# A change to a kernel

A Trainium2 kernel in Tile. Each change is traced through the code before it is run; then its result is given, and at the end why.

## The inputs

From the reference program:

~~~python
D_MODEL = 1024
BATCH = 1
SEQ = 2048
DEPTH = 1
CHUNK = 64
D_POOL = D_MODEL // 2
POOL_WINDOWS = (2, 4, 8, 16)
N_POOL_GROUPS = len(POOL_WINDOWS)
POOL_GROUP_DIM = D_POOL // N_POOL_GROUPS
D_ATTN = D_MODEL - D_POOL
N_HEADS = 8
HEAD_DIM = D_ATTN // N_HEADS
LEFT_CHUNKS = 8
BAND = LEFT_CHUNKS + 1
REL_MAX = 128
REL_MIN = CHUNK - 1
N_REL = REL_MIN + REL_MAX + 1
D_FF = 4 * D_MODEL
D_IN = D_POOL + 3 * D_ATTN
N_MOD = 6
ALPHA = (2.0 * DEPTH) ** 0.25
BETA = (8.0 * DEPTH) ** -0.25
LN_EPS = 1e-5
MASK_VALUE = -1e30
kernel_name = "hybrid_pool_chunkattn_deepnorm_adaln"
_drawn_inputs = setup_inputs
def setup_inputs(seed: int = 0) -> dict:
    key = jax.random.key(seed)
    ks = jax.random.split(key, 16)
    f32 = jnp.float32
    nrm = lambda k, shape, s: jax.random.normal(k, shape, f32) * s
    return {
        "x": nrm(ks[0], (BATCH, SEQ, D_MODEL), 1.0),
        "c": nrm(ks[1], (BATCH, D_MODEL), 1.0),
        "w_ada": nrm(ks[2], (DEPTH, D_MODEL, N_MOD * D_MODEL), 0.1 * D_MODEL ** -0.5),
        "b_ada": nrm(ks[3], (DEPTH, N_MOD * D_MODEL), 0.02),
        "w_in": nrm(ks[4], (DEPTH, D_MODEL, D_IN), D_MODEL ** -0.5),
        "w_pool": nrm(ks[5], (DEPTH, N_POOL_GROUPS, POOL_GROUP_DIM, POOL_GROUP_DIM), POOL_GROUP_DIM ** -0.5),
        "pool_scale": 1.0 + nrm(ks[6], (DEPTH, D_POOL), 0.1),
        "rel_bias": nrm(ks[7], (DEPTH, N_HEADS, N_REL), 0.1),
        "w_out": nrm(ks[8], (DEPTH, D_MODEL, D_MODEL), BETA * D_MODEL ** -0.5),
        "ln1_g": 1.0 + nrm(ks[9], (DEPTH, D_MODEL), 0.02),
        "ln1_b": nrm(ks[10], (DEPTH, D_MODEL), 0.02),
        "w_ff1": nrm(ks[11], (DEPTH, D_MODEL, D_FF), D_MODEL ** -0.5),
        "w_ff2": nrm(ks[12], (DEPTH, D_FF, D_MODEL), BETA * D_FF ** -0.5),
        "ln2_g": 1.0 + nrm(ks[13], (DEPTH, D_MODEL), 0.02),
        "ln2_b": nrm(ks[14], (DEPTH, D_MODEL), 0.02),
    }
def setup_inputs(seed=0):
    import zlib
    import numpy as np
    out = dict(_drawn_inputs(seed))
    spreads = {}
    factors = {'rel_bias': 8.0, 'ln1_g': 2.735, 'ln1_b': 2.763, 'ln2_g': 2.75, 'ln2_b': 2.873}
    for name, (base, spread) in spreads.items():
        noise = np.random.default_rng([zlib.crc32(name.encode()), seed]).standard_normal(out[name].shape)
        drawn = base * np.exp(spread * noise) if base else spread * noise
        out[name] = __import__('jax').numpy.asarray(drawn.astype(out[name].dtype))
    for name, factor in factors.items():
        out[name] = (out[name] * factor).astype(out[name].dtype)
    return out
~~~

## The kernel

This version passes the check below. Parts that the changes do not touch are left out, as marked.

~~~python
from contextlib import ExitStack
import concourse.bass as bass
import concourse.tile as tile
from concourse import mybir
from concourse._compat import with_exitstack
from concourse.masks import make_identity
F32 = mybir.dt.float32
F32R = mybir.dt.float32r
AF = mybir.ActivationFunctionType
ALU = mybir.AluOpType
T, D, H, DH, NF = 2048, 1024, 8, 64, 4096
ALPHA = 2.0 ** 0.25
EPS = 1e-5
WINDOWS = (2, 4, 8, 16)
BIG = 1e30
V_C, V_SH1, V_SC1, V_SH2, V_SC2, V_G, V_B, V_PS, V_CNT = 0, 8, 16, 24, 32, 40, 48, 56, 60
NV = 60 + 64
@with_exitstack
def trunk_layer(ctx: ExitStack, tc: tile.TileContext, xT, x, wada1, wada2, vecs, rows, win, wpT, wout,
                bias, w1, w2, out):
    nc = tc.nc
    PS, DR = bass.MemoryType.PSUM, bass.MemoryType.DRAM
    ctx.enter_context(tc.manual_schedule())
    const = ctx.enter_context(tc.tile_pool(name="const", bufs=1))
    stream = ctx.enter_context(tc.tile_pool(name="stream", bufs=1))
    dram = ctx.enter_context(tc.tile_pool(name="scratch", bufs=1, space=DR))
    yS = [dram.tile([8, 128, 8, 128], F32, name=f"yS{i}") for i in range(2)]
    kS = [dram.tile([64, 2, 512], F32R, name=f"kS{i}") for i in range(8)]
    vS = [dram.tile([128, 4, 2, 128], F32R, name=f"vS{i}") for i in range(4)]
    woS = dram.tile([4, 128, 1024], F32, name="woS")
    gS = [dram.tile([1, 1024], F32, name=f"gS{i}") for i in range(2)]
    hS = dram.tile([128, 8, 1024], F32, name="hS")
    xS = [dram.tile([1024, 1024], F32, name=f"xS{i}") for i in range(2)]
    ident = const.tile([128, 128], F32, name="ident")
    make_identity(nc, ident)
    ones = const.tile([128, 1], F32, name="ones")
    nc.vector.memset(ones, 1.0)
    mhalf = const.tile([128, 1], F32, name="mhalf")
    nc.gpsimd.memset(mhalf, -0.5)
    vec = const.tile([128, NV], F32, name="vec")
    nc.sync.dma_start(vec, vecs)
    mod1 = const.tile([128, 8, 2], F32, name="mod1")
    mods = const.tile([128, 2, 8], F32, name="mods")
    uh = const.tile([128, 4, 16], F32, name="uh")
    nc.gpsimd.memset(uh, 0.0)
    small = ctx.enter_context(tc.tile_pool(name="small", bufs=2))
    def split(hl_h, hl_l, src, low):
        nc.scalar.copy(hl_h, src)
        low.tensor_sub(hl_l, src, hl_h.bitcast(F32))
    class Stream:
        def __init__(self):
            self.items, self.raw, self.hl = [], {}, {}
            self.n_dma = self.n_split = 0
        def add(self, src, low, mul=None, dst=None):
            self.items.append((src, low, mul, dst))
            return len(self.items) - 1
        def dma_to(self, i):
            while self.n_dma <= min(i, len(self.items) - 1):
                r = stream.tile([128, 1024], F32, name="raw", tag="raw", bufs=2)
                nc.sync.dma_start(r, self.items[self.n_dma][0])
                self.raw[self.n_dma] = r
                self.n_dma += 1
        def split_to(self, i):
            for _ in self.split_some(i):
                pass
        def split_some(self, i):
            while self.n_split <= min(i, len(self.items) - 1):
# ... lines 68 to 74 left out
                hl = dst() if dst else stream.tile([128, 2, 1024], F32R, name="hl", tag="hl", bufs=3)
# ... lines 76 to 79 left out
                self.dma_to(j + 2)
        def get(self, i, ahead=2):
            if ahead is not None:
                self.split_to(i + ahead)
            return self.hl.pop(i)
    st = Stream()
    FIRST = ("A0", "V0", "U0")
    ORDER = [["A1", "U1", "A2", "V1", "A3", "U2", "A4", "V2", "A5", "U3", "A6", "V3", "A7"],
# ... lines 88 to 90 left out
    for hf in range(2):
        for name in ORDER[hf]:
            a_items[hf, name] = st.add(win[where[name[0]] + int(name[1])], nc.gpsimd)
    late = {}
    yi = [st.add(yS[t // 8][t % 8].rearrange("p k c -> p (k c)"), nc.vector) for t in range(16)]
# ... lines 96 to 102 left out
                def mul(r, n=n):
                    r3 = r.rearrange("p (k c) -> p k c", k=2)
                    nc.vector.tensor_mul(r3, r3, late["g2"][:, None, n * 512:n * 512 + 512].to_broadcast([128, 2, 512]))
# ... lines 106 to 108 left out
    bigp = tc.tile_pool(name="big", bufs=1, side="right")
    big = bigp.__enter__()
    hT = big.tile([128, 2, 8, 1024], F32R, name="hT", tag="big")
    e = small.tile([128, 8], F32, name="e")
    cs = const.tile([128, 8], F32, name="cs")
# ... lines 114 to 119 left out
    psA = tc.tile_pool(name="psA", bufs=1, space=PS)
    pp = psA.__enter__()
    def dbank():
        return pp.tile([128, 512], F32, name="d", tag="d", bufs=3)
    def wide(tag):
        return pp.tile([128, 1024], F32, name=tag, tag=tag, bufs=1)
    adap = tc.tile_pool(name="ada", bufs=1)
    ada = adap.__enter__()
    NF0 = len(FIRST)
    wf = ada.tile([128, 2, 8, NF0, 128], F32R, name="wf")
    s0 = wide("S")
    first = {(0, 0): s0[:, 0:512], (0, 1): s0[:, 512:1024], (1, 0): dbank(), (1, 1): dbank(), (2, 0): dbank(),
             (2, 1): pp.tile([128, 512], F32, name="pv", tag="pv", bufs=1)}
    ld = {}
    def load0(k):
        wr = ada.tile([128, NF0, 128], F32, name="wr", bufs=3)
        for j, name in enumerate(FIRST):
            nc.sync.dma_start(wr[:, j, :], win[where[name[0]] + int(name[1]), :, k * 128:k * 128 + 128])
        sc = ada.tile([128, 8, 128], F32, name="sc", bufs=3)
        nc.sync.dma_start(sc, wada1[8 + k])
        sh = ada.tile([128, 8, 128], F32, name="sh", bufs=3)
        nc.sync.dma_start(sh, wada1[k])
        xk = ada.tile([128, 1024], F32, name="xk", bufs=3)
        nc.sync.dma_start(xk, xT[k, :, 0:1024])
        ld[k] = (wr, sh, sc, xk)
    def low0(k):
        nc.vector.tensor_sub(hT[:, 1, k, :], ld[k][3], hT[:, 0, k, :].bitcast(F32))
    def dense0(k):
        for c in range(NF0):
            for tb in range(2):
                for i, (a, b) in enumerate(((0, 0), (1, 0), (0, 1))):
                    nc.tensor.matmul(first[c, tb], wf[:, a, k, c, :], hT[:, b, k, tb * 512:tb * 512 + 512],
                                     start=(k == 0 and i == 0), stop=(k == 7 and i == 2))
    def early0(k):
        wr, sh, sc, xk = ld[k]
        nc.gpsimd.tensor_mul(sc, sc, cs[:, :, None].to_broadcast([128, 8, 128]))
        split(wf[:, 0, k], wf[:, 1, k], wr, nc.gpsimd)
# ... lines 157 to 159 left out
    for k in range(8):
# ... lines 161 to 163 left out
        ac = ada.tile([128, 3, 128], F32, name="ac", bufs=2)
# ... lines 165 to 172 left out
        nc.tensor.matmul(pm[:, 0:1], ac[:, 1, :], ones, start=False, stop=True)
        nc.tensor.matmul(pm[:, 1:2], ac[:, 2, :], ones, start=True, stop=True)
        if k:
            low0(k - 1)
            dense0(k - 1)
        if k < 7:
            early0(k + 1)
        nc.vector.tensor_add(mod1[:, k, :], pm[:, 0:2], v1[:, k, :])
        nc.scalar.activation(xk, xk, AF.Identity, bias=mod1[:, k, 0:1], scale=mod1[:, k, 1:2])
        nc.scalar.copy(hT[:, 0, k, :], xk)
    low0(7)
    st.split_to(1)
    dense0(7)
    adap.__exit__(None, None, None)
    attnp = tc.tile_pool(name="attn", bufs=1)
    ap = attnp.__enter__()
    later, clock = [], [0]
    def after(n, f):
        later.append((clock[0] + n, f))
    def tick(n=1):
        clock[0] += n
        while later and later[0][0] <= clock[0]:
            later.pop(0)[1]()
    def flush():
        while later:
            later.pop(0)[1]()
    def xr_tile():
        return ap.tile([128, 512], F32, name="xr", tag="xr", bufs=4)
    def h_pieces(tb):
        c0, cols = 1024 + tb * 512, slice(tb * 512, tb * 512 + 512)
        rs = {}
        def load(k):
            rs[k] = xr_tile()
            nc.sync.dma_start(rs[k], xT[k, :, c0:c0 + 512])
        for k in range(4):
            load(k)
        yield
        for k in range(8):
            r = rs.pop(k)
            nc.gpsimd.tensor_scalar(r, r, mod1[:, k, 1:2], mod1[:, k, 0:1], op0=ALU.mult, op1=ALU.add)
            split(hT[:, 0, k, cols], hT[:, 1, k, cols], r, nc.vector)
            if k + 4 < 8:
                load(k + 4)
            yield
    Qt, Kt, Vt = {}, {}, {}
    def alloc(hf, kind, idx):
        if kind == "A":
            Qt[hf, idx] = ap.tile([128, 1024], F32R, name="q", bufs=2)
            Kt[hf, idx] = kk = ap.tile([128, 2, 1536], F32R, name="k", bufs=2)
            if hf:
                for s in range(2):
                    nc.sync.dma_start(kk[64 * s:64 * s + 64, :, 0:512].bitcast(F32), kS[idx].bitcast(F32))
        elif kind == "V":
            Vt[hf, idx] = vv = ap.tile([128, 12, 2, 128], F32R, name="v", bufs=2)
            if hf:
                nc.sync.dma_start(vv[:, 0:4].bitcast(F32), vS[idx].bitcast(F32))
    def evac(hf, kind, idx, tb, ps, bank):
        cols = slice(tb * 512, tb * 512 + 512)
        if kind == "A":
            q, kk = Qt[hf, idx], Kt[hf, idx]
            kc = slice(512 + tb * 512, 1024 + tb * 512)
            nc.scalar.activation(q[0:64, cols], ps[0:64], AF.Copy, scale=-0.125)
            nc.scalar.copy(kk[64:128, 0, kc], ps[64:128])
            yield
            nc.vector.scalar_tensor_tensor(q[64:128, cols], ps[0:64], -0.125, q[0:64, cols].bitcast(F32),
                                           op0=ALU.mult, op1=ALU.subtract)
            yield
            nc.vector.tensor_sub(kk[64:128, 1, kc], ps[64:128], kk[64:128, 0, kc].bitcast(F32))
            def copy():
                nc.sync.dma_start(kk[0:64, :, kc].bitcast(F32), kk[64:128, :, kc].bitcast(F32))
                if hf == 0 and tb == 1:
                    nc.sync.dma_start(kS[idx].bitcast(F32), kk[64:128, :, kc].bitcast(F32))
            after(12, copy)
        elif kind == "V":
            vv = Vt[hf, idx]
            vt = ap.tile([128, 512], F32, name="vt", bufs=1)
            nc.scalar.copy(vt, ps)
            for _ in range(6):
                yield
            pt = bank()
            for j in range(4):
                nc.tensor.transpose(pt[:, j * 128:j * 128 + 128], vt[:, j * 128:j * 128 + 128], ident)
            o = vv[:, 4 + tb * 4:8 + tb * 4]
            src = pt.rearrange("p (j h d) -> p j h d", j=4, h=2)
            nc.scalar.copy(o[:, :, :, 0:64], src)
            nc.vector.tensor_sub(o[:, :, :, 64:128], src, o[:, :, :, 0:64].bitcast(F32))
            if hf == 0 and tb == 1:
                after(12, lambda: nc.sync.dma_start(vS[idx].bitcast(F32), o.bitcast(F32)))
        else:
            wd = WINDOWS[idx]
            u = ap.tile([128, 528], F32, name="u", bufs=1)
            nc.scalar.copy(u[:, 16:528], ps)
            nc.gpsimd.tensor_copy(u[:, 0:16], uh[:, idx, :])
            nc.gpsimd.tensor_copy(uh[:, idx, :], u[:, 512:528])
            ws = [ap.tile([128, 528], F32, name=f"ws{i}", bufs=1) for i in range(2)]
            cur, lo, sh, i = u, 0, 1, 0
            while sh < wd:
                lo += sh
                nc.gpsimd.tensor_add(ws[i][:, lo:528], cur[:, lo:528], cur[:, lo - sh:528 - sh])
                cur, i, sh = ws[i], 1 - i, 2 * sh
                for _ in range(3):
                    yield
            pl = ws[i][:, 16:528]
            for _ in range(20 - 3 * (idx + 1)):
                yield
            if hf == 0 and tb == 0:
                nc.vector.tensor_mul(cur[:, 16:32], cur[:, 16:32], vec[:, V_CNT + 16 * idx:V_CNT + 16 * idx + 16])
            nc.vector.scalar_tensor_tensor(pl, cur[:, 16:528], 1.0 / wd, u[:, 16:528], op0=ALU.mult,
                                           op1=ALU.subtract)
            after(12, lambda: nc.sync.dma_start(
                yS[hf][tb * 4:tb * 4 + 4, :, idx, :].rearrange("t p c -> p t c"),
                pl.rearrange("p (t c) -> p t c", t=4)))
    def run(g):
        for _ in g:
            pass
    done, pend = set(), []
    def both(c, name):
        for tb in range(2):
            yield from evac(0, name[0], int(name[1]), tb, first[c, tb], dbank)
    for c, name in enumerate(FIRST):
        alloc(0, name[0], int(name[1]))
        g = both(c, name)
        pend.append((g, (0, name)))
    scored, valued = [0], [0]
    def finish_evacs(n=1):
        for p in list(pend):
            if next(p[0], "end") == "end":
                pend.remove(p)
                if p[1]:
                    done.add(p[1])
    def dense():
        for hf in range(2):
            for name in ORDER[hf]:
                kind, idx = name[0], int(name[1])
                while (kind == "A" and scored[0] < 8 * (hf * 8 + idx - 1)) or (
                        kind == "V" and valued[0] < 16 * (hf * 4 + idx - 1)):
                    yield "blocked"
                prep = st.split_some(a_items[hf, name] + 2)
                w = st.get(a_items[hf, name], None).rearrange("p a (k c) -> p a k c", k=8)
                alloc(hf, kind, idx)
                for tb in range(2):
                    side = None
                    if (hf, name) in ((0, "A7"), (1, "A0")) and tb != hf:
                        side = h_pieces(hf)
                        next(side)
                    ps = dbank()
                    n = 0
                    for k in range(8):
                        if side and tb == 0:
                            next(side, None)
                        for a, b in ((0, 0), (0, 1), (1, 0)):
                            nc.tensor.matmul(ps, w[:, a, k, :], hT[:, b, k, tb * 512:tb * 512 + 512],
                                             start=(n == 0), stop=(n == 23))
                            n += 1
                            yield
                        if tb == 0 and k in (2, 4, 6):
                            next(prep, None)
                        if side and tb == 1:
                            next(side, None)
                    pend.append((evac(hf, kind, idx, tb, ps, dbank), (hf, name) if tb else None))
                run(prep)
    dn = dense()
    def step(n):
        for i in range(n):
            tick()
            finish_evacs()
            got = next(dn, "end")
            if got == "end":
                while pend:
                    finish_evacs()
                tick(n)
                next(wop, None)
                return 0
            if got == "blocked":
                return n - i
        return 0
    def ensure(hf, name):
        while (hf, name) not in done:
            step(1)
    def extras():
        xa_tile = lambda: ap.tile([128, 1024], F32, name="xa", tag="xa", bufs=1)
        jobs = []
        def ada_job(v, what, k, n, box):
            def load():
                box[k, n] = xr_tile()
                c = v * 1024 + n * 512
                nc.sync.dma_start(box[k, n], wada2[k, :, c:c + 512])
            def work():
                if (k, n) == (0, 0):
                    box["xa"] = xa_tile()
                xa, r = box["xa"][:, n * 512:n * 512 + 512], box.pop((k, n))
                if k == 0:
                    nc.vector.tensor_scalar(xa, r, cs[:, 0:1], None, op0=ALU.mult)
                else:
                    nc.vector.scalar_tensor_tensor(xa, r, cs[:, k:k + 1], xa, op0=ALU.mult, op1=ALU.add)
            return load, work
        def row_job(gi, n, box):
            def load():
                box["b", n] = xr_tile()
                nc.sync.dma_start(box["b", n][0:1, :], rows[gi:gi + 1, n * 512:n * 512 + 512])
            def work():
                ps, xa = dbank(), box["xa"][:, n * 512:n * 512 + 512]
                nc.tensor.matmul(ps[0:1, :], ones, xa, start=True, stop=True)
                nc.vector.scalar_tensor_tensor(xa[0:1], ps[0:1, :], 1.0, box.pop(("b", n))[0:1, :], op0=ALU.add,
                                               op1=ALU.add)
                after(8, lambda: nc.sync.dma_start(gS[gi][:, n * 512:n * 512 + 512], xa[0:1]))
            return load, work
        def col_job(m, vb, box):
            def work():
                ps, xa = dbank(), box["xa"]
                for j in range(8):
                    nc.tensor.matmul(ps[:, j:j + 1], xa[:, j * 128:j * 128 + 128], ones, start=True, stop=True)
                nc.vector.scalar_tensor_tensor(mods[:, m, :], ps[:, 0:8], float(m), vec[:, vb:vb + 8],
                                               op0=ALU.add, op1=ALU.add)
            return (lambda: None), work
        def pool_job(g, n, box):
            def load():
                box[g, n] = xr_tile()
                nc.sync.dma_start(box[g, n], wout[g, :, n * 512:n * 512 + 512])
                if n == 0:
                    box["wp", g] = ap.tile([128, 128], F32, name="wp", bufs=2)
                    nc.sync.dma_start(box["wp", g], wpT[g])
            def work():
                if n == 0:
                    box["o"] = xa_tile()
                r = box.pop((g, n))
                nc.gpsimd.tensor_scalar(r, r, vec[:, V_PS + g:V_PS + g + 1], 1.0, op0=ALU.mult, op1=ALU.mult)
                ps, o = dbank(), box["o"][:, n * 512:n * 512 + 512]
                nc.tensor.matmul(ps, box["wp", g], r, start=True, stop=True)
                nc.scalar.copy(o, ps)
                after(8, lambda: nc.sync.dma_start(woS[g, :, n * 512:n * 512 + 512], o))
            return load, work
        for v, what in enumerate(("g1", "sh2", "sc2", "g2")):
            box = {}
            for k in range(8):
                for n in range(2):
                    jobs.append(ada_job(v, what, k, n, box))
            if what[0] == "g":
                for n in range(2):
                    jobs.append(row_job(0 if what == "g1" else 1, n, box))
            else:
                jobs.append(col_job(0 if what == "sh2" else 1, V_SH2 if what == "sh2" else V_SC2, box))
        box = {}
        for g in range(4):
            for n in range(2):
                jobs.append(pool_job(g, n, box))
        for i in range(len(jobs) + 2):
            if i < len(jobs):
                jobs[i][0]()
            if i >= 2:
                jobs[i - 2][1]()
            yield
    ex = extras()
    units = [(hf, h, i) for hf in range(2) for h in range(8) for i in range(8)]
    PTt = ap.tile([128, 2, 6, 256], F32R, name="PT")
    for a in range(2):
        nc.gpsimd.memset(PTt[:, a, 5, 0:128].bitcast(F32), 0.0)
        nc.gpsimd.memset(PTt[:, a, 0, 128:256].bitcast(F32), 0.0)
    biases, P, ysb = {}, {}, {}
    def load_bias(hf, h):
        b = ap.tile([128, 640], F32, name="bias", bufs=2)
        nc.sync.dma_start(b, bias[h])
        biases[hf, h] = b
    def prepare_bias(hf, h):
        b = biases[hf, h]
        nc.gpsimd.tensor_scalar(b, b, -1.0, 1.0, op0=ALU.mult, op1=ALU.mult)
        nc.gpsimd.memset(b[0:64, 576:640], BIG)
        nc.gpsimd.memset(b[64:128, 0:64], BIG)
    def scores(n):
        hf, h, i = units[n]
# ... lines 443 to 445 left out
        S = pp.tile([128, 1024], F32, name="S", tag="S", bufs=1)
        np_ = 2 if w > 512 else 1
        wp = w // np_
# ... lines 449 to 453 left out
        s = ap.tile([128, 640], F32, name="s", bufs=4)
        m = small.tile([128, 2], F32, name="m", bufs=4)
# ... lines 456 to 461 left out
    def normalise(n):
        s, m, nk = P[n]
        nc.vector.reciprocal(m[:, 1:2], m[:, 1:2])
        nc.gpsimd.tensor_scalar(s[:, 0:nk * 128], s[:, 0:nk * 128], m[:, 1:2], 1.0, op0=ALU.mult, op1=ALU.mult)
    def transposes(n):
        hf, h, i = units[n]
        s, m, nk = P.pop(n)
        e = i % 2
        t = pp.tile([128, 1024], F32, name="T", tag="T", bufs=1)
        for j in range(nk):
            nc.tensor.transpose(t[:, j * 128:j * 128 + 128], s[:, j * 128:j * 128 + 128], ident)
        return t, e, nk
    def probs(t, e, nk):
        lo = e + 5 - nk
        src = t[:, 0:nk * 128].rearrange("p (j q) -> p j q", j=nk)
        oh = PTt[:, 0, lo:lo + nk, e * 128:e * 128 + 128]
        ol = PTt[:, 1, lo:lo + nk, e * 128:e * 128 + 128]
        nc.scalar.copy(oh, src)
        nc.vector.tensor_sub(ol, src, oh.bitcast(F32))
    def values(n):
        hf, h, i = units[n]
        gi = hf * 8 + i
        lo = 4 - min(gi, 4)
        pv = pp.tile([128, 256], F32, name="pv", tag="pv", bufs=1)
# ... lines 486 to 493 left out
    def combine(n, pv):
        hf, h, i = units[n]
        if i == 0:
            ysb[hf, h] = ap.tile([64, 1024], F32, name="y", bufs=1)
        yl = ap.tile([64, 256], F32, name="yl", bufs=1)
        y = ysb[hf, h]
        nc.scalar.copy(yl, pv[64:128])
        nc.vector.tensor_add(y[:, i * 128:i * 128 + 256], pv[0:64], yl)
        if i == 6:
            def store():
                nc.sync.dma_start(yS[hf][:, (h % 2) * 64:(h % 2) * 64 + 64, 4 + h // 2, :].rearrange("t p c -> p t c"),
                                  y.rearrange("p (t c) -> p t c", t=8))
            after(12, store)
    def wo_pieces():
        run(ex)
        wo = big.tile([128, 2, 8, 1024], F32R, name="wo", tag="big")
        box["wo"] = wo
        r1 = ap.tile([128, 1024], F32, name="xa", tag="xa", bufs=1)
        nc.sync.dma_start(r1, gS[0].to_broadcast([128, 1024]))
        rs = {}
        def load(i):
            k, n = divmod(i, 2)
            rs[i] = xr_tile()
            nc.sync.dma_start(rs[i], (woS[k] if k < 4 else wout[k])[:, n * 512:n * 512 + 512])
        for i in range(4):
            load(i)
        yield
        for i in range(16):
            k, n = divmod(i, 2)
            r, cols = rs.pop(i), slice(n * 512, n * 512 + 512)
            nc.vector.tensor_mul(r, r, r1[:, cols])
            split(wo[:, 0, k, cols], wo[:, 1, k, cols], r, nc.vector if n else nc.gpsimd)
            if i + 4 < 16:
                load(i + 4)
            if n:
                yield
    box = {}
    wop = wo_pieces()
    NU = len(units)
    QUOTA = [(15 * 48) / 64.0, (14 * 48) / 61.0]
# ... lines 534 to 537 left out
    LA = 3
    debt = 0.0
    for n in range(-LA, NU + 2):
        m = n + LA
        if m < NU:
            hf, h, i = units[m]
            if i == 0:
                ensure(hf, f"A{h}")
                flush()
            if i == 3 and m + 5 < NU:
                load_bias(*units[m + 5][:2])
            if i == 5 and m + 3 < NU:
                prepare_bias(*units[m + 3][:2])
            scores(m)
            scored[0] = m + 1
        if 0 <= m - 1 < NU:
            normalise(m - 1)
        if n < 0:
            step(4)
            continue
        debt += QUOTA[0 if n < 64 else 1]
        quota = min(int(debt), 16)
        debt -= quota
        debt += step(quota // 2)
        t = transposes(n) if n < NU else None
        pv = None
        if 2 <= n and n % 2 == 0:
            hf, h, i = units[n - 2]
            if i == 0:
                ensure(hf, f"V{h // 2}")
            pv = values(n - 2)
            valued[0] = n
        if t:
            probs(*t)
        if pv is not None:
            combine(n - 2, pv)
        if n < NU:
            debt += step(quota - quota // 2)
            if n < 57 or n > 66:
                next(ex, None)
    flush()
    run(wop)
    wo = box["wo"]
    attnp.__exit__(None, None, None)
    h2p = ctx.enter_context(tc.tile_pool(name="h2", bufs=1))
    h2 = h2p.tile([128, 2, 8, 1024], F32R, name="h2")
    rowp = ctx.enter_context(tc.tile_pool(name="rows", bufs=1))
    def row(src, name):
        r = rowp.tile([128, 1024], F32, name=name, tag=name)
        nc.sync.dma_start(r, src.to_broadcast([128, 1024]))
        return r
    ln = ctx.enter_context(tc.tile_pool(name="ln", bufs=1))
    xt = {}
    def load_x(t):
        xt[t] = ln.tile([128, 1024], F32, name="xt", bufs=2)
        nc.sync.dma_start(xt[t], x[t * 128:t * 128 + 128, :])
# ... lines 594 to 599 left out
    a2 = const.tile([128, 8], F32, name="a2")
    b2 = const.tile([128, 8], F32, name="b2")
    nc.vector.tensor_mul(a2, vec[:, V_G:V_G + 8], mods[:, 1, :])
    nc.vector.tensor_mul(b2, vec[:, V_B:V_B + 8], mods[:, 1, :])
    nc.vector.tensor_add(b2, b2, mods[:, 0, :])
    def norm(z, n):
        s6 = small.tile([128, 2, 6], F32, name="s6", bufs=3)
        for i in range(2):
            nc.vector.bn_stats(s6[:, i, :], z[:, i * 512:i * 512 + 512])
        mv = small.tile([128, 4], F32, name="mv", bufs=3)
        nc.vector.bn_aggr(mv[:, 0:2], s6)
        nc.gpsimd.tensor_scalar(mv[:, 1:2], mv[:, 1:2], EPS, 1.0, op0=ALU.add, op1=ALU.mult)
        nc.gpsimd.tensor_tensor(mv[:, 2:3], mv[:, 1:2], mhalf, op=ALU.pow)
        nc.gpsimd.tensor_scalar(mv[:, 3:4], mv[:, 0:1], mv[:, 2:3], -1.0, op0=ALU.mult, op1=ALU.mult)
        nc.scalar.activation(n, z, AF.Identity, bias=mv[:, 3:4], scale=mv[:, 2:3])
    n_tiles = {}
    def ln1_tail(t):
        n = n_tiles.pop(t)
        pt = pp.tile([128, 1024], F32, name="T", tag=("T", "S")[t % 2], bufs=1)
        for k in range(8):
            nc.tensor.transpose(pt[:, k * 128:k * 128 + 128], n[:, k * 128:k * 128 + 128], ident)
        h = ln.tile([128, 8, 128], F32, name="h", bufs=1)
        nc.vector.tensor_mul(h, pt.rearrange("p (k c) -> p k c", k=8), a2[:, :, None].to_broadcast([128, 8, 128]))
        nc.vector.tensor_add(h, h, b2[:, :, None].to_broadcast([128, 8, 128]))
        if t < 8:
            cols = slice(t * 128, t * 128 + 128)
            split(h2[:, 0, :, cols], h2[:, 1, :, cols], h, nc.vector)
        else:
            nc.sync.dma_start(hS[:, :, (t - 8) * 128:(t - 7) * 128], h)
        nc.gpsimd.tensor_mul(n, n, ag)
        nc.gpsimd.tensor_add(n, n, ab)
        nc.sync.dma_start(xS[t // 8][(t % 8) * 128:(t % 8) * 128 + 128, :], n)
    def wout_half(t, n, k, yc, ps):
        cols = slice(n * 512, n * 512 + 512)
        for i, (a, b) in enumerate(((0, 0), (0, 1), (1, 0))):
            nc.tensor.matmul(ps, yc[:, a, k, :], wo[:, b, k, cols], start=(k == 0 and i == 0), stop=(k == 7 and i == 2))
    def residual(t, n, ps):
        cols = slice(n * 512, n * 512 + 512)
        z = xt[t]
        nc.vector.scalar_tensor_tensor(z[:, cols], z[:, cols], ALPHA, ps, op0=ALU.mult, op1=ALU.add)
    def ln1_head(t):
        n_tiles[t] = ln.tile([128, 1024], F32, name="n", bufs=2)
        norm(xt.pop(t), n_tiles[t])
        if t + 2 < 16:
            load_x(t + 2)
    y2 = [st.get(yi[t], 1 - t).rearrange("p a (k c) -> p a k c", k=8) for t in range(2)]
    ps2 = {(t, n): dbank() if (t, n) != (1, 1) else pp.tile([128, 512], F32, name="pv", tag="pv", bufs=1)
           for t in range(2) for n in range(2)}
    for k in range(8):
        for t in range(2):
            for n in range(2):
                wout_half(t, n, k, y2[t], ps2[t, n])
    for t in range(2):
        for n in range(2):
            residual(t, n, ps2[t, n])
        ln1_head(t)
    for t in range(2, 16):
        yc = st.get(yi[t]).rearrange("p a (k c) -> p a k c", k=8)
        for n in range(2):
            ps = dbank()
            for k in range(8):
                wout_half(t, n, k, yc, ps)
            if n == 0:
                if t == 2:
                    ln1_tail(0)
                ln1_tail(t - 1)
            residual(t, n, ps)
        ln1_head(t)
        if t == 12:
            late["g2"] = row(gS[1], "r0")
    late["h2"] = h2
    ln1_tail(15)
    psA.__exit__(None, None, None)
    bigp.__exit__(None, None, None)
    ffp = ctx.enter_context(tc.tile_pool(name="ff", bufs=1, side="right"))
    psp = ctx.enter_context(tc.tile_pool(name="psF", bufs=1, space=PS))
    l2g = row(rows[4:5], "r1")
    l2b = row(rows[5:6], "r2")
    def fbank():
        return psp.tile([128, 512], F32, name="f", tag="f", bufs=8)
    fT = ffp.tile([128, 2, 4, 1024], F32R, name="fT")
    acc = ffp.tile([128, 8, 1024], F32, name="acc")
    todo = []
    def background():
        if todo:
            todo.pop(0)()
    def load_acc(b, t):
        nc.sync.dma_start(acc[:, t, :], xS[b][t * 128:t * 128 + 128, :])
    outs, lns = {}, {}
    def stats(t, z, halves=(0, 1)):
        if 0 in halves:
            lns[t] = (small.tile([128, 2, 6], F32, name="s6", bufs=3), small.tile([128, 4], F32, name="mv", bufs=3))
        s6, mv = lns[t]
        for i in halves:
            nc.vector.bn_stats(s6[:, i, :], z[:, i * 512:i * 512 + 512])
        if 1 in halves:
            nc.vector.bn_aggr(mv[:, 0:2], s6)
            nc.gpsimd.tensor_scalar(mv[:, 1:2], mv[:, 1:2], EPS, 1.0, op0=ALU.add, op1=ALU.mult)
            nc.gpsimd.tensor_tensor(mv[:, 2:3], mv[:, 1:2], mhalf, op=ALU.pow)
    def ln2(t):
        mv = lns.pop(t)[1]
        outs[t] = n = ln.tile([128, 1024], F32, name="n", bufs=2)
        nc.vector.scalar_tensor_tensor(n, acc[:, t, :], mv[:, 0:1], l2g, op0=ALU.subtract, op1=ALU.mult)
        nc.vector.scalar_tensor_tensor(n, n, mv[:, 2:3], l2b, op0=ALU.mult, op1=ALU.add)
    def put(b, t):
        nc.sync.dma_start(out[b * 1024 + t * 128:b * 1024 + t * 128 + 128, :], outs.pop(t))
    def ff2(b, c, bank, t, n, j, w):
        for k in range(2):
            tk = slice(t * 128, t * 128 + 128)
            for i, (p, q) in enumerate(((0, 0), (0, 1), (1, 0))):
                nc.tensor.matmul(bank, fT[:, p, 2 * j + k, tk], w[:, q, k, :],
                                 start=(j == 0 and k == 0 and i == 0), stop=(j == 1 and k == 1 and i == 2))
    def add(t, n, bank):
        cols = slice(n * 512, n * 512 + 512)
        nc.vector.tensor_add(acc[:, t, cols], acc[:, t, cols], bank)
    hr = {}
    def load_h(k):
        hr[k] = ln.tile([128, 1024], F32, name="xt", bufs=2)
        nc.sync.dma_start(hr[k], hS[:, k, :])
    def split_h(k):
        split(h2[:, 0, k, :], h2[:, 1, k, :], hr.pop(k), nc.vector)
        if k + 2 < 8:
            load_h(k + 2)
    for t in range(8):
        load_acc(0, t)
    for b in range(2):
        for c in range(8):
            for f in range(4):
                w = st.get(f_items[b, c, "1", f]).rearrange("p a (k c) -> p a k c", k=8)
                for tb in range(2):
                    cols = slice(tb * 512, tb * 512 + 512)
                    ps = fbank()
                    i = 0
                    for k in range(8):
                        for p, q in ((0, 0), (0, 1), (1, 0)):
                            nc.tensor.matmul(ps, w[:, p, k, :], h2[:, q, k, cols], start=(i == 0), stop=(i == 23))
                            i += 1
                    r = ln.tile([128, 512], F32, name="r", bufs=3)
                    nc.scalar.activation(r, ps, AF.Relu)
                    nc.gpsimd.tensor_mul(r, r, r)
                    split(fT[:, 0, f, cols], fT[:, 1, f, cols], r, nc.vector)
                    background()
                    if f == 3:
                        background()
            if (b, c) != (1, 7):
# ... lines 745 to 747 left out
                for n in range(2):
                    banks = [fbank() for _ in range(8)]
                    for j in range(2):
                        w = st.get(f_items[b, c, "2", 2 * n + j]).rearrange("p a (k c) -> p a k c", k=2)
                        for k in range(2):
                            for t in range(8):
                                tk = slice(t * 128, t * 128 + 128)
                                for i, (p, q) in enumerate(((0, 0), (0, 1), (1, 0))):
                                    nc.tensor.matmul(banks[t], fT[:, p, 2 * j + k, tk], w[:, q, k, :],
                                                     start=(j == 0 and k == 0 and i == 0),
# ... lines 758 to 763 left out
                    def back(t):
                        def go():
                            if t < 8:
                                stats(t, acc[:, t, :])
                            if 1 <= t <= 8:
                                ln2(t - 1)
                            if t >= 2:
                                load_acc(1, t - 2)
                                put(0, t - 2)
                        return go
# ... lines 774 to 786 left out
_OUT = (2048, 1024)
def kernel(x, c, w_ada, b_ada, w_in, w_pool, pool_scale, rel_bias, w_out, ln1_g, ln1_b, w_ff1, w_ff2,
# ... lines 789 to 799 left out
    tiles = lambda w, n: w.reshape(8, 128, n, 128).transpose(2, 1, 0, 3).reshape(n, 128, 1024)
# ... lines 801 to 826 left out
    args = [nc.dram_tensor(f"in_{n}_dram", v.shape, F32, kind="ExternalInput").ap() for n, v in arrays.items()]
    args.append(nc.dram_tensor("out_0_dram", _OUT, F32, kind="ExternalOutput").ap())
# ... lines 829 to 833 left out
~~~

## The check

Each version is built for the chip and then run in the instruction-level simulator with its race detector on. The run must end, and the outputs must be finite and agree with the reference within bounds. A version can fail by a data race, a semaphore race, a deadlock, NaN or inf, wrong values, a read of memory that it has not written, or a refusal by the build. The simulator fills memory that was never written with NaN and refuses most reads of bytes that still belong to an earlier tile. Tile gives a tile its slot at its first write; tiles of one tag take their slots in the order in which the code first writes them, while other ready work may be reordered; a deadlock over slots is found when the kernel is built.

## Change 1, to the kernel above

~~~diff
--- before.py
+++ after.py
@@ -41,8 +41,6 @@
     nc.sync.dma_start(vec, vecs)
     mod1 = const.tile([128, 8, 2], F32, name="mod1")
     mods = const.tile([128, 2, 8], F32, name="mods")
-    uh = const.tile([128, 4, 16], F32, name="uh")
-    nc.gpsimd.memset(uh, 0.0)
     small = ctx.enter_context(tc.tile_pool(name="small", bufs=2))
     def split(hl_h, hl_l, src, low):
         nc.scalar.copy(hl_h, src)
@@ -186,6 +184,8 @@
     adap.__exit__(None, None, None)
     attnp = tc.tile_pool(name="attn", bufs=1)
     ap = attnp.__enter__()
+    uh = ap.tile([128, 4, 16], F32, name="uh")
+    nc.gpsimd.memset(uh, 0.0)
     later, clock = [], [0]
     def after(n, f):
         later.append((clock[0] + n, f))
@@ -207,13 +207,18 @@
         for k in range(4):
             load(k)
         yield
-        for k in range(8):
-            r = rs.pop(k)
-            nc.gpsimd.tensor_scalar(r, r, mod1[:, k, 1:2], mod1[:, k, 0:1], op0=ALU.mult, op1=ALU.add)
-            split(hT[:, 0, k, cols], hT[:, 1, k, cols], r, nc.vector)
-            if k + 4 < 8:
-                load(k + 4)
-            yield
+        for k in range(10):
+            if k < 8:
+                r = rs[k]
+                nc.gpsimd.tensor_scalar(r, r, mod1[:, k, 1:2], mod1[:, k, 0:1], op0=ALU.mult, op1=ALU.add)
+            if 1 <= k < 9:
+                nc.scalar.copy(hT[:, 0, k - 1, cols], rs[k - 1])
+            if k >= 2:
+                nc.vector.tensor_sub(hT[:, 1, k - 2, cols], rs.pop(k - 2), hT[:, 0, k - 2, cols].bitcast(F32))
+                if k + 2 < 8:
+                    load(k + 2)
+            if k < 7 or k == 9:
+                yield
     Qt, Kt, Vt = {}, {}, {}
     def alloc(hf, kind, idx):
         if kind == "A":
@@ -247,7 +252,7 @@
             vv = Vt[hf, idx]
             vt = ap.tile([128, 512], F32, name="vt", bufs=1)
             nc.scalar.copy(vt, ps)
-            for _ in range(6):
+            for _ in range(9):
                 yield
             pt = bank()
             for j in range(4):
@@ -292,10 +297,14 @@
     for c, name in enumerate(FIRST):
         alloc(0, name[0], int(name[1]))
         g = both(c, name)
-        pend.append((g, (0, name)))
+        pend.append((g, (0, name), name[0]))
     scored, valued = [0], [0]
     def finish_evacs(n=1):
+        kinds = set()
         for p in list(pend):
+            if p[2] in kinds:
+                continue
+            kinds.add(p[2])
             if next(p[0], "end") == "end":
                 pend.remove(p)
                 if p[1]:
@@ -329,19 +338,22 @@
                             next(prep, None)
                         if side and tb == 1:
                             next(side, None)
-                    pend.append((evac(hf, kind, idx, tb, ps, dbank), (hf, name) if tb else None))
+                    pend.append((evac(hf, kind, idx, tb, ps, dbank), (hf, name) if tb else None, kind))
                 run(prep)
     dn = dense()
-    def step(n):
+    def step(n, evacs=True):
         for i in range(n):
             tick()
-            finish_evacs()
+            if evacs:
+                finish_evacs()
+                if i % 2:
+                    finish_evacs()
             got = next(dn, "end")
             if got == "end":
-                while pend:
-                    finish_evacs()
-                tick(n)
-                next(wop, None)
+                for _ in range(n - i):
+                    if evacs:
+                        finish_evacs()
+                    tick()
                 return 0
             if got == "blocked":
                 return n - i
@@ -349,8 +361,7 @@
     def ensure(hf, name):
         while (hf, name) not in done:
             step(1)
-    def extras():
-        xa_tile = lambda: ap.tile([128, 1024], F32, name="xa", tag="xa", bufs=1)
+    def extras(part, xr_tile, xa_tile):
         jobs = []
         def ada_job(v, what, k, n, box):
             def load():
@@ -392,17 +403,20 @@
                 if n == 0:
                     box["wp", g] = ap.tile([128, 128], F32, name="wp", bufs=2)
                     nc.sync.dma_start(box["wp", g], wpT[g])
+            def scale():
+                r = box[g, n]
+                nc.gpsimd.tensor_scalar(r, r, vec[:, V_PS + g:V_PS + g + 1], 1.0, op0=ALU.mult, op1=ALU.mult)
             def work():
                 if n == 0:
                     box["o"] = xa_tile()
-                r = box.pop((g, n))
-                nc.gpsimd.tensor_scalar(r, r, vec[:, V_PS + g:V_PS + g + 1], 1.0, op0=ALU.mult, op1=ALU.mult)
                 ps, o = dbank(), box["o"][:, n * 512:n * 512 + 512]
-                nc.tensor.matmul(ps, box["wp", g], r, start=True, stop=True)
+                nc.tensor.matmul(ps, box["wp", g], box.pop((g, n)), start=True, stop=True)
                 nc.scalar.copy(o, ps)
                 after(8, lambda: nc.sync.dma_start(woS[g, :, n * 512:n * 512 + 512], o))
-            return load, work
+            return (load, scale), ((lambda: None), work)
         for v, what in enumerate(("g1", "sh2", "sc2", "g2")):
+            if (0, 1, 1, 2)[v] != part:
+                continue
             box = {}
             for k in range(8):
                 for n in range(2):
@@ -413,16 +427,23 @@
             else:
                 jobs.append(col_job(0 if what == "sh2" else 1, V_SH2 if what == "sh2" else V_SC2, box))
         box = {}
-        for g in range(4):
-            for n in range(2):
-                jobs.append(pool_job(g, n, box))
+        if part == 0:
+            for g in range(4):
+                for n in range(2):
+                    jobs += pool_job(g, n, box)
+        left[part] = len(jobs) + 2
         for i in range(len(jobs) + 2):
+            yield
+            left[part] -= 1
             if i < len(jobs):
                 jobs[i][0]()
             if i >= 2:
                 jobs[i - 2][1]()
-            yield
-    ex = extras()
+    left = {}
+    xa_tile = lambda: ap.tile([128, 1024], F32, name="xa", tag="xa", bufs=1)
+    ex = [extras(p, xr_tile, xa_tile) for p in range(2)]
+    for g in ex:
+        next(g)
     units = [(hf, h, i) for hf in range(2) for h in range(8) for i in range(8)]
     PTt = ap.tile([128, 2, 6, 256], F32R, name="PT")
     for a in range(2):
@@ -505,7 +526,8 @@
                                   y.rearrange("p (t c) -> p t c", t=8))
             after(12, store)
     def wo_pieces():
-        run(ex)
+        run(ex[1])
+        flush()
         wo = big.tile([128, 2, 8, 1024], F32R, name="wo", tag="big")
         box["wo"] = wo
         r1 = ap.tile([128, 1024], F32, name="xa", tag="xa", bufs=1)
@@ -558,7 +580,7 @@
         debt += QUOTA[0 if n < 64 else 1]
         quota = min(int(debt), 16)
         debt -= quota
-        debt += step(quota // 2)
+        debt += step(quota // 2, False)
         t = transposes(n) if n < NU else None
         pv = None
         if 2 <= n and n % 2 == 0:
@@ -573,11 +595,31 @@
             combine(n - 2, pv)
         if n < NU:
             debt += step(quota - quota // 2)
-            if n < 57 or n > 66:
-                next(ex, None)
+        if n < 50 or 68 <= n < 122:
+            part, until = (0, 50) if n < 50 else (1, 122)
+            if left[part] >= until - n or not any(p[2] != "U" for p in pend):
+                next(ex[part], None)
+        if n >= NU - 2:
+            next(wop)
+    while pend:
+        finish_evacs()
     flush()
+    def wout_half(t, n, k, yc, ps):
+        cols = slice(n * 512, n * 512 + 512)
+        for i, (a, b) in enumerate(((0, 0), (0, 1), (1, 0))):
+            nc.tensor.matmul(ps, yc[:, a, k, :], wo[:, b, k, cols], start=(k == 0 and i == 0), stop=(k == 7 and i == 2))
+    st.split_to(yi[1])
+    y2 = [st.get(yi[t], None).rearrange("p a (k c) -> p a k c", k=8) for t in range(2)]
+    ps2 = {(t, n): dbank() if (t, n) != (1, 1) else pp.tile([128, 512], F32, name="pv", tag="pv", bufs=1)
+           for t in range(2) for n in range(2)}
+    wo = box["wo"]
+    st.split_to(yi[2])
+    for k in range(8):
+        next(wop, None)
+        for t in range(2):
+            for n in range(2):
+                wout_half(t, n, k, y2[t], ps2[t, n])
     run(wop)
-    wo = box["wo"]
     attnp.__exit__(None, None, None)
     h2p = ctx.enter_context(tc.tile_pool(name="h2", bufs=1))
     h2 = h2p.tile([128, 2, 8, 1024], F32R, name="h2")
@@ -612,6 +654,8 @@
         nc.gpsimd.tensor_tensor(mv[:, 2:3], mv[:, 1:2], mhalf, op=ALU.pow)
         nc.gpsimd.tensor_scalar(mv[:, 3:4], mv[:, 0:1], mv[:, 2:3], -1.0, op0=ALU.mult, op1=ALU.mult)
         nc.scalar.activation(n, z, AF.Identity, bias=mv[:, 3:4], scale=mv[:, 2:3])
+    ex.append(extras(2, lambda: ln.tile([128, 512], F32, name="r", bufs=3),
+                     lambda: ln.tile([128, 1024], F32, name="xa", bufs=1)))
     n_tiles = {}
     def ln1_tail(t):
         n = n_tiles.pop(t)
@@ -629,54 +673,52 @@
         nc.gpsimd.tensor_mul(n, n, ag)
         nc.gpsimd.tensor_add(n, n, ab)
         nc.sync.dma_start(xS[t // 8][(t % 8) * 128:(t % 8) * 128 + 128, :], n)
-    def wout_half(t, n, k, yc, ps):
-        cols = slice(n * 512, n * 512 + 512)
-        for i, (a, b) in enumerate(((0, 0), (0, 1), (1, 0))):
-            nc.tensor.matmul(ps, yc[:, a, k, :], wo[:, b, k, cols], start=(k == 0 and i == 0), stop=(k == 7 and i == 2))
     def residual(t, n, ps):
         cols = slice(n * 512, n * 512 + 512)
         z = xt[t]
         nc.vector.scalar_tensor_tensor(z[:, cols], z[:, cols], ALPHA, ps, op0=ALU.mult, op1=ALU.add)
     def ln1_head(t):
-        n_tiles[t] = ln.tile([128, 1024], F32, name="n", bufs=2)
+        n_tiles[t] = ln.tile([128, 1024], F32, name="n", bufs=3)
         norm(xt.pop(t), n_tiles[t])
         if t + 2 < 16:
             load_x(t + 2)
-    y2 = [st.get(yi[t], 1 - t).rearrange("p a (k c) -> p a k c", k=8) for t in range(2)]
-    ps2 = {(t, n): dbank() if (t, n) != (1, 1) else pp.tile([128, 512], F32, name="pv", tag="pv", bufs=1)
-           for t in range(2) for n in range(2)}
-    for k in range(8):
-        for t in range(2):
-            for n in range(2):
-                wout_half(t, n, k, y2[t], ps2[t, n])
     for t in range(2):
         for n in range(2):
             residual(t, n, ps2[t, n])
         ln1_head(t)
+    late["h2"] = h2
     for t in range(2, 16):
         yc = st.get(yi[t]).rearrange("p a (k c) -> p a k c", k=8)
+        both = wide("S") if t == 2 else None
         for n in range(2):
-            ps = dbank()
+            ps = both[:, n * 512:n * 512 + 512] if both is not None else dbank()
             for k in range(8):
                 wout_half(t, n, k, yc, ps)
-            if n == 0:
-                if t == 2:
+            if n == 0 and t > 2:
+                if t == 3:
                     ln1_tail(0)
+                    ln1_tail(1)
                 ln1_tail(t - 1)
-            residual(t, n, ps)
+            if t != 2:
+                residual(t, n, ps)
+        if t == 2:
+            residual(2, 0, both[:, 0:512])
+            residual(2, 1, both[:, 512:1024])
         ln1_head(t)
+        for _ in range(2 if t < 14 else 0):
+            next(ex[2], None)
+        tick(12)
         if t == 12:
+            run(ex[2])
+            flush()
             late["g2"] = row(gS[1], "r0")
-    late["h2"] = h2
-    ln1_tail(15)
-    psA.__exit__(None, None, None)
     bigp.__exit__(None, None, None)
     ffp = ctx.enter_context(tc.tile_pool(name="ff", bufs=1, side="right"))
-    psp = ctx.enter_context(tc.tile_pool(name="psF", bufs=1, space=PS))
+    psF = {}
     l2g = row(rows[4:5], "r1")
     l2b = row(rows[5:6], "r2")
     def fbank():
-        return psp.tile([128, 512], F32, name="f", tag="f", bufs=8)
+        return psF["p"].tile([128, 512], F32, name="f", tag="f", bufs=8)
     fT = ffp.tile([128, 2, 4, 1024], F32R, name="fT")
     acc = ffp.tile([128, 8, 1024], F32, name="acc")
     todo = []
@@ -698,7 +740,7 @@
             nc.gpsimd.tensor_tensor(mv[:, 2:3], mv[:, 1:2], mhalf, op=ALU.pow)
     def ln2(t):
         mv = lns.pop(t)[1]
-        outs[t] = n = ln.tile([128, 1024], F32, name="n", bufs=2)
+        outs[t] = n = ln.tile([128, 1024], F32, name="n", bufs=3)
         nc.vector.scalar_tensor_tensor(n, acc[:, t, :], mv[:, 0:1], l2g, op0=ALU.subtract, op1=ALU.mult)
         nc.vector.scalar_tensor_tensor(n, n, mv[:, 2:3], l2b, op0=ALU.mult, op1=ALU.add)
     def put(b, t):
@@ -728,7 +770,7 @@
                 w = st.get(f_items[b, c, "1", f]).rearrange("p a (k c) -> p a k c", k=8)
                 for tb in range(2):
                     cols = slice(tb * 512, tb * 512 + 512)
-                    ps = fbank()
+                    ps = fbank() if psF else dbank()
                     i = 0
                     for k in range(8):
                         for p, q in ((0, 0), (0, 1), (1, 0)):
@@ -738,6 +780,10 @@
                     nc.scalar.activation(r, ps, AF.Relu)
                     nc.gpsimd.tensor_mul(r, r, r)
                     split(fT[:, 0, f, cols], fT[:, 1, f, cols], r, nc.vector)
+                    if not psF:
+                        ln1_tail(15)
+                        psA.__exit__(None, None, None)
+                        psF["p"] = ctx.enter_context(tc.tile_pool(name="psF", bufs=1, space=PS))
                     background()
                     if f == 3:
                         background()
~~~

### Trace

1. The hunks in order.
 - `uh` moves from `const` to `ap`, and its memset goes with it.
 - `h_pieces` is skewed over 10 trips (tag `xr`, 4 slots, buffer `hT`).
 - V evacuation waits 9 yields instead of 6.
 - `pend` entries carry a kind, and `finish_evacs` advances one generator per kind.
 - `step` gains `evacs`, a second call on odd `i`, and a new end branch that no longer starts `wop`.
 - `extras` becomes three parts with passed-in `xr_tile` and `xa_tile`; pool jobs are split in two.
 - `wo_pieces` runs `ex[1]` and flushes.
 - The main loop gets new windows and calls `next(wop)` from n=126.
 - The first two `wout` tiles move before `attnp.__exit__` (tags `d`, `pv`, `hl`).
 - `ln` gains `xa`, an earlier use of `r`, and `n` at 3 slots.
 - t=2 uses PSUM tag `S`; tails 0 and 1 move to t=3.
 - `ln1_tail(15)` and the psA/psF switch move inside the first FF1 tile.

2. `uh`. The first access is `nc.gpsimd.tensor_copy(u[:, 0:16], uh[:, idx, :])` in `evac`, driven only after the memset. For one idx, tb=0 refills `uh` on its first call. The kind gate keeps tb=1 behind tb=0, so the halo order holds.

3. `h_pieces` counts. There is one yield before the loop, yields at k=0..6, and one at k=9, so 9 in all. Callers do `next(side)` plus eight more, also 9. Trip 0: scale 0. Trip 2: scale 2, copy 1, subtract 0, load 4, which makes four live `xr`. Trip 9: subtract 7. Is any piece missed? Copy covers 0..7 (`1 <= k < 9`) and subtract covers 0..7. All are written before the other half's matmuls use them: for hf=1, the eighth `next` comes at k=7 of tb=0, before tb=1 reads columns 512:1024.

4. Does `extras` share `xr` with `h_pieces`? Part 0 has 16+2+16=34 jobs, so `left` is 36. Once `left[0] >= 50 - n` (n=14 at the earliest) it advances on every n, so it ends by n=49. Dense does 20 steps before the loop, 12 in the prelude, then 11.25 per n. A7's tb=1 starts at step 12*48+24=600; about 594 are done by n=50. `h_pieces(0)` therefore opens near n=51. Part 1 starts at n=68, after `h_pieces(1)`. The two do not meet.

5. Pool jobs. With load at i, scale runs at i+2 and work at i+3, and the next load is at i+2. At most two `xr` and one `wp` per g are live. `box["o"]` changes two units after the last copy, about 22 ticks, and the store is queued with `after(8, ...)`. The store is therefore issued before the next `xa` write.

6. Start of the evacuations and the `d` slots. V0 tb0, V0 tb1 and U0 tb0 hold `d`; U0 tb1 holds `pv`. Call 1 copies V0 tb0 and U0 tb0, freeing two. A1's bank takes one, and V0's `pt` at call 10 takes the other. A0 finishes on call 5. The prelude gives 1 + 30 + 3*6 = 49 calls, and U0 tb1 is copied on call 21, before `values(0)` writes `pv` at n=2. No slot waits on a later read.

7. Later V evacuations. A column half is 24 dense steps. A unit makes about 5 steps without evacuation and 6 with 9 calls. V needs 10 calls, at worst 5+6+5+1=17 ticks, so the single `vt` is free before tb=1.

8. Later U evacuations. U needs 21 calls, up to about 29 ticks, so tb=1 queues behind tb=0 for a few ticks. For idx 1 and 3 `pl` is `ws[0]`. Does tb=1's first add into `ws0` precede, in code, the store `after(12, ...)` of tb=0? It does. Before the change the same inversion was present: 21 ticks plus 12 is 33, past 24. The store needs only the earlier vector result, and it sits on the sync queue while the add waits on GpSimd. A cycle would need a sync transfer between them that waits on a GpSimd operation after the add. The candidate is `self.dma_to(j + 2)` behind a `split_some` piece. The first piece follows k=2, about 9 steps into the next item, and the store falls some 14 to 17 steps in. The yields in `split_some` are left out, so whether `dma_to` falls that early cannot be fixed. This stays a risk, not a finding.

9. `U` banks. Holding U tb1's bank a few ticks longer leaves the next item's bank and one spare, so three `d` slots suffice.

10. Has dense finished before `wo` replaces `hT`? It needs 29 items of 48, or 1392 steps. By n=125 it has 32 + 720 + 62*11.016, about 1435, and stalls carry over in `debt`. `ensure` adds steps when behind. `next(wop)` comes at n=126. The remaining evacuations read PSUM, not `hT`, and `while pend` plus `flush()` drain them before `st.split_to(yi[1])`.

11. `wop` order. n=126..129 makes four calls: loads, then pieces 0, 1, 2. Trip k of the `wout` loop first makes piece k+3, so `wo[:, :, k]` is always written before its matmul. `gS[0]` and `woS` come from part 0, long complete and flushed. `wo = box["wo"]` is bound before `wout_half` runs.

12. Stream. `st.split_to(yi[2])` holds three `hl` tiles in three slots. At t=2 `st.get` asks for yi[3] and yi[4], whose slots come from y2 tiles already consumed by issued matmuls. The yS[0] parts were stored around n=66 or earlier.

13. LN1. `n` holds tiles 0, 1, 2 in three slots. At t=3 tails 0, 1, 2 run before head 3. At t=2 `both` is two separate banks of `S`, each with its own `start`; tail 1 writes `S` after both residuals. Rebinding `both` is harmless because the old generators were already made.

14. Part 2 has 18 jobs, 20 trips. `r` has three slots: load i, with i-1 and i-2 live. Two calls per t for t=2..12 make 22, one spent reaching the first yield. The `tick(12)` calls write `gS[1]` before `late["g2"]` reads it. The first W2 split comes later.

15. Space at FF, per partition: stream 32 KiB, h2 64, `fT`+`acc` 64, `ln` 8+12+4+6+4=34, rows 12 if the unseen `ag`, `ab` reuse `r1`, `r2`. That is 206 KiB = 210944 bytes. Constants are about 1296 without `uh`, and `small` about 480, giving 212720. The Trainium skill gives 224 less 16, about 208 KiB. It fits by only about 100 bytes, and the 256 bytes of `uh` leaving `const` matter. The rows tags lie in left-out lines, so no refusal can be claimed.

16. PSUM switch. psA is 3+2+2+1=8 banks. The first FF1 tile takes `d`, is read by Relu, then tail 15 uses `S`, then psA closes and psF takes eight. `h2` needs only t<8 for b=0, and `load_acc(0, t)` reads xS[0], stored by then. Tail 15 writes xS[1] and `hS`, needed later.

17. Weighing: no printed line yields a certain fault. The riskiest access is tb=1's add into `ws0` ahead of the delayed store. The tight SBUF total comes next. A pass is forecast, with deadlock or lack of space as the residual risks.

Verdict before the run: it passes the check (chance of passing: 72 in 100).

### Result

The version passed the check.

## Why change 1 passed

A near version deadlocked:

~~~text
DeadlockException: Deadlock detected!
Tile xa_6248 (needed by I-6249, InstDMACopy from kernel.py::515) is waiting for a slot of tag 'xa' (without tag= or offset=, a tile's tag is its name) of pool 'attn' (bufs=1); all of that tag's slots are held by xa_6194.
If the tiles on a line above must be live at the same time, raise bufs= for their tag or give some of them another tag.
  line 851, in kernel: with tile.TileContext(nc) as tc:
~~~

From that version to this one (the hunks that bear on the fault; 10 others are left out):

~~~diff
--- before.py
+++ after.py
@@ -404,5 +416,5 @@
             return (load, scale), ((lambda: None), work)
         for v, what in enumerate(("g1", "sh2", "sc2", "g2")):
-            if v // 2 != part:
+            if (0, 1, 1, 2)[v] != part:
                 continue
             box = {}
@@ -510,4 +528,5 @@
     def wo_pieces():
         run(ex[1])
+        flush()
         wo = big.tile([128, 2, 8, 1024], F32R, name="wo", tag="big")
         box["wo"] = wo
@@ -577,12 +596,10 @@
         if n < NU:
             debt += step(quota - quota // 2)
+        if n < 50 or 68 <= n < 122:
+            part, until = (0, 50) if n < 50 else (1, 122)
+            if left[part] >= until - n or not any(p[2] != "U" for p in pend):
+                next(ex[part], None)
         if n >= NU - 2:
             next(wop)
-            if n == 50:
-                run(ex[0])
-            if n < 50:
-                next(ex[0], None)
-            elif n >= 68:
-                next(ex[1], None)
     while pend:
         finish_evacs()
~~~

The easiest place to break is the handover of the one `xa` slot in pool `attn` at the start of `wo_pieces`, where `r1` takes that tag and a sync DMA first writes it.

In the near version the lines that advance `ex` sit inside `if n >= NU - 2:`, after `next(wop)`. Hence `run(ex[1])` does all of part 1 at once, and `v // 2` puts `g2` there. Its `row_job` leaves `after(8, ...)` stores that read `xa`. No tick follows, so the DMA into `r1` is written ahead of them. It waits for the slot (`xa_6248`), the slot (`xa_6194`, likely the `g2` tile) waits for the stores, and the stores sit later in code on the same queue. The deciding rule comes from the message and the code: a tile that takes a single slot must be written after the last read of the earlier tile, where both go through one queue that `tc.manual_schedule()` keeps in the written order.

The passing version breaks this cycle in three ways. `flush()` after `run(ex[1])` emits pending stores, and `(0, 1, 1, 2)[v]` leaves part 1 only `ada_job`s and `col_job`s, which defer nothing. `g2` moves to `ln`'s own `xa`. Taking the loop lines out of the nest ends part 1 by n=121, before `wo_pieces` starts, and also lets part 0 run, which in the near version never did before `gS[0]` was to be read. Each fix alone: not run.

On a chip. No chip run of this version is shown, and a pass in the simulator leaves that open.

The trace in hindsight. The forecast was right, but no step examined the `xa` slot taken by `r1`; step 5 checked that tag only among the pool jobs, and step 11 only the order of `gS[0]` and `woS`.

Step 7 is false in "at worst 5+6+5+1=17 ticks": a quota of 12 has a first half of 6, so 5+6+6+1=18 is reachable, still under 24.

Step 8's doubt is settled, since the version passed: no cycle formed. Step 15's doubt is settled as well, since the build found room. Step 8 rested on left-out lines of `split_some`, and step 15 on a guess about `ag` and `ab`.

To carry over. When deferred stores read a single-slot tile and a later tile of that tag is first written by a DMA on the same queue, check that every deferred store is emitted before that DMA, most of all where a job generator is drained at once without ticks.
